# Reordered start-up loads, constants and weight splits, and a rescheduled opening of the output projection

A Trainium2 kernel in raw Bass, reviewed for correctness before it was run.

## The reference

~~~python
import jax, jax.numpy as jnp
from jax import lax
import numpy as np
D_MODEL = 2048
BATCH = 1
SEQ = 512
DEPTH = 1
PLE_DIM = 256
MLA_HEADS = 8
QK_NOPE = 128
QK_ROPE = 64
V_HEAD = 128
Q_LORA = 512
KV_LORA = 256
ROPE_THETA = 10000.0
Q_BLOCK = 128
SGU_GROUPS = 8
SGU_GROUP_DIM = 128
CHUNK = 128
MLA_WIDTH = MLA_HEADS * V_HEAD
SGU_WIDTH = SGU_GROUPS * SGU_GROUP_DIM
MIX_WIDTH = MLA_WIDTH + SGU_WIDTH
OFF_CKV = Q_LORA
OFF_KR = Q_LORA + KV_LORA
OFF_U = OFF_KR + QK_ROPE
OFF_V = OFF_U + SGU_WIDTH
IN_COLS = OFF_V + SGU_WIDTH
PEER_HEADS = 8
PEER_KEYS = 128
PEER_QDIM = 256
PEER_TOPK = 16
N_EXPERTS = PEER_KEYS * PEER_KEYS
EPS = 1e-6
kernel_name = "hymba_mla_sgu_peer_ple_block"
def rmsnorm(x, g):
    xf = x.astype(jnp.float32)
    y = xf * lax.rsqrt(jnp.mean(xf * xf, axis=-1, keepdims=True) + EPS)
    return (y * g.astype(jnp.float32)).astype(x.dtype)
def layernorm(x, g, b):
    xf = x.astype(jnp.float32)
    mu = jnp.mean(xf, axis=-1, keepdims=True)
    xc = xf - mu
    y = xc * lax.rsqrt(jnp.mean(xc * xc, axis=-1, keepdims=True) + EPS)
    return (y * g.astype(jnp.float32) + b.astype(jnp.float32)).astype(x.dtype)
def rope(x, pos):
    half = x.shape[-1] // 2
    freqs = ROPE_THETA ** (-jnp.arange(half, dtype=jnp.float32) / half)
    ang = pos.astype(jnp.float32)[..., None] * freqs
    cos = jnp.cos(ang)[:, :, None, :]
    sin = jnp.sin(ang)[:, :, None, :]
    xf = x.astype(jnp.float32)
    x1, x2 = xf[..., :half], xf[..., half:]
    out = jnp.concatenate([x1 * cos - x2 * sin, x2 * cos + x1 * sin], axis=-1)
    return out.astype(x.dtype)
def causal_block_attention(q, k, v):
    B, S, H, Dq = q.shape
    nb = S // Q_BLOCK
    scale = Dq ** -0.5
    qb = jnp.moveaxis(q.reshape(B, nb, Q_BLOCK, H, Dq), 1, 0)
    k_pos = jnp.arange(S)
    def one(args):
        q_blk, start = args
        s = jnp.einsum('bqhd,bkhd->bhqk', q_blk, k, preferred_element_type=jnp.float32) * scale
        q_pos = start + jnp.arange(Q_BLOCK)
        mask = k_pos[None, :] <= q_pos[:, None]
        s = jnp.where(mask[None, None], s, -jnp.inf)
        pr = jax.nn.softmax(s, axis=-1)
        return jnp.einsum('bhqk,bkhd->bqhd', pr.astype(v.dtype), v)
    starts = jnp.arange(nb) * Q_BLOCK
    out = lax.map(one, (qb, starts))
    return jnp.moveaxis(out, 0, 1).reshape(B, S, H, v.shape[-1])
def mla(c_q, c_kv, k_r, pos, g_cq, w_uq, g_ckv, w_ukv):
    B, S, _ = c_q.shape
    q = (rmsnorm(c_q, g_cq) @ w_uq).reshape(B, S, MLA_HEADS, QK_NOPE + QK_ROPE)
    kv = (rmsnorm(c_kv, g_ckv) @ w_ukv).reshape(B, S, MLA_HEADS, QK_NOPE + V_HEAD)
    q_nope, q_rope = q[..., :QK_NOPE], rope(q[..., QK_NOPE:], pos)
    k_nope, v = kv[..., :QK_NOPE], kv[..., QK_NOPE:]
    k_rope = rope(k_r[:, :, None, :], pos)
    q = jnp.concatenate([q_nope, q_rope], axis=-1)
    k = jnp.concatenate([k_nope, jnp.broadcast_to(k_rope, (B, S, MLA_HEADS, QK_ROPE))], axis=-1)
    o = causal_block_attention(q, k, v)
    return o.reshape(B, S, MLA_WIDTH)
def chunked_sgu(u, v, g_ln, b_ln, w_s, b_s):
    B, S, _ = u.shape
    nc = S // CHUNK
    u = jax.nn.gelu(u).reshape(B, nc, CHUNK, SGU_GROUPS, SGU_GROUP_DIM)
    v = layernorm(jax.nn.gelu(v).reshape(B, S, SGU_GROUPS, SGU_GROUP_DIM), g_ln, b_ln)
    v = v.reshape(B, nc, CHUNK, SGU_GROUPS, SGU_GROUP_DIM)
    w = w_s * jnp.tril(jnp.ones((CHUNK, CHUNK), dtype=w_s.dtype))[None]
    mixed = jnp.einsum('gts,bcsgd->bctgd', w, v) + jnp.transpose(b_s)[None, None, :, :, None]
    return (u * mixed).reshape(B, S, SGU_WIDTH)
def peer(a, w_q, k1, k2, u_exp, v_exp):
    B, S, D = a.shape
    half = PEER_QDIM // 2
    q = (a @ w_q).reshape(B, S, PEER_HEADS, PEER_QDIM)
    s1 = jnp.einsum('bshd,hnd->bshn', q[..., :half], k1, preferred_element_type=jnp.float32)
    s2 = jnp.einsum('bshd,hnd->bshn', q[..., half:], k2, preferred_element_type=jnp.float32)
    t1, i1 = lax.top_k(s1, PEER_TOPK)
    t2, i2 = lax.top_k(s2, PEER_TOPK)
    cand = (t1[..., :, None] + t2[..., None, :]).reshape(B, S, PEER_HEADS, PEER_TOPK * PEER_TOPK)
    cand_idx = (i1[..., :, None] * PEER_KEYS + i2[..., None, :]).reshape(B, S, PEER_HEADS, PEER_TOPK * PEER_TOPK)
    top, sel = lax.top_k(cand, PEER_TOPK)
    experts = jnp.take_along_axis(cand_idx, sel, axis=-1)
    gates = jax.nn.softmax(top, axis=-1)
    nc = S // CHUNK
    def to_chunks(t):
        return jnp.moveaxis(t.reshape((B, nc, CHUNK) + t.shape[2:]), 1, 0)
    def one(args):
        a_c, e_c, g_c = args
        u_sel = jnp.take(u_exp, e_c, axis=0)
        h = jnp.einsum('bthkd,btd->bthk', u_sel, a_c, preferred_element_type=jnp.float32)
        w = (g_c * jax.nn.gelu(h)).astype(a_c.dtype)
        v_sel = jnp.take(v_exp, e_c, axis=0)
        return jnp.einsum('bthk,bthkd->btd', w, v_sel)
    out = lax.map(one, (to_chunks(a), to_chunks(experts), to_chunks(gates)))
    return jnp.moveaxis(out, 0, 1).reshape(B, S, D)
def setup_inputs(seed: int = 0) -> dict:
    key = jax.random.key(seed)
    ks = iter(jax.random.split(key, 40))
    def nrm(shape, scale):
        return jax.random.normal(next(ks), shape, dtype=jnp.float32) * scale
    def gain(shape):
        return 1.0 + nrm(shape, 0.02)
    L = DEPTH
    x = nrm((BATCH, SEQ, D_MODEL), 1.0)
    p = nrm((DEPTH, BATCH, SEQ, PLE_DIM), 1.0)
    positions = (jax.random.randint(next(ks), (BATCH, 1), 0, 4096, dtype=jnp.int32)
                 + jnp.arange(SEQ, dtype=jnp.int32)[None, :])
    return {
        "x": x,
        "p": p,
        "positions": positions,
        "g_mix": gain((L, D_MODEL)),
        "w_in": nrm((L, D_MODEL, IN_COLS), D_MODEL ** -0.5),
        "g_cq": gain((L, Q_LORA)),
        "w_uq": nrm((L, Q_LORA, MLA_HEADS * (QK_NOPE + QK_ROPE)), Q_LORA ** -0.5),
        "g_ckv": gain((L, KV_LORA)),
        "w_ukv": nrm((L, KV_LORA, MLA_HEADS * (QK_NOPE + V_HEAD)), KV_LORA ** -0.5),
        "g_ln_sgu": gain((L, SGU_GROUPS, SGU_GROUP_DIM)),
        "b_ln_sgu": nrm((L, SGU_GROUPS, SGU_GROUP_DIM), 0.02),
        "w_sgu": nrm((L, SGU_GROUPS, CHUNK, CHUNK), CHUNK ** -0.5),
        "b_sgu": gain((L, SGU_GROUPS, CHUNK)),
        "g_out_attn": gain((L, MLA_WIDTH)),
        "g_out_sgu": gain((L, SGU_WIDTH)),
        "w_out": nrm((L, MIX_WIDTH, D_MODEL), MIX_WIDTH ** -0.5),
        "g_ffn": gain((L, D_MODEL)),
        "w_peer_q": nrm((L, D_MODEL, PEER_HEADS * PEER_QDIM), D_MODEL ** -0.5),
        "peer_k1": nrm((L, PEER_HEADS, PEER_KEYS, PEER_QDIM // 2), (PEER_QDIM // 2) ** -0.5),
        "peer_k2": nrm((L, PEER_HEADS, PEER_KEYS, PEER_QDIM // 2), (PEER_QDIM // 2) ** -0.5),
        "peer_u": nrm((L, N_EXPERTS, D_MODEL), D_MODEL ** -0.5),
        "peer_v": nrm((L, N_EXPERTS, D_MODEL), PEER_HEADS ** -0.5),
        "g_ple": gain((L, D_MODEL)),
        "w_ple_gate": nrm((L, D_MODEL, D_MODEL), D_MODEL ** -0.5),
        "w_ple_proj": nrm((L, PLE_DIM, D_MODEL), PLE_DIM ** -0.5),
        "g_final": gain((D_MODEL,)),
    }
def reference(x, p, positions, g_mix, w_in, g_cq, w_uq, g_ckv, w_ukv, g_ln_sgu, b_ln_sgu,
              w_sgu, b_sgu, g_out_attn, g_out_sgu, w_out, g_ffn, w_peer_q, peer_k1, peer_k2,
              peer_u, peer_v, g_ple, w_ple_gate, w_ple_proj, g_final):
    h = x
    for i in range(DEPTH):
        z = rmsnorm(h, g_mix[i]) @ w_in[i]
        c_q = z[..., :OFF_CKV]
        c_kv = z[..., OFF_CKV:OFF_KR]
        k_r = z[..., OFF_KR:OFF_U]
        u = z[..., OFF_U:OFF_V]
        v = z[..., OFF_V:]
        o_attn = rmsnorm(mla(c_q, c_kv, k_r, positions, g_cq[i], w_uq[i], g_ckv[i], w_ukv[i]),
                         g_out_attn[i])
        o_sgu = rmsnorm(chunked_sgu(u, v, g_ln_sgu[i], b_ln_sgu[i], w_sgu[i], b_sgu[i]),
                        g_out_sgu[i])
        h = h + jnp.concatenate([o_attn, o_sgu], axis=-1) @ w_out[i]
        h = h + peer(rmsnorm(h, g_ffn[i]), w_peer_q[i], peer_k1[i], peer_k2[i], peer_u[i], peer_v[i])
        gate = jax.nn.sigmoid(rmsnorm(h, g_ple[i]) @ w_ple_gate[i])
        h = h + gate * (p[i] @ w_ple_proj[i])
    return rmsnorm(h, g_final)
_drawn_inputs = setup_inputs
def setup_inputs(seed=0):
    import zlib
    import numpy as np
    out = dict(_drawn_inputs(seed))
    spreads = {}
    factors = {'g_cq': 3.633,
     'g_ckv': 2.765,
     'g_ln_sgu': 23.554,
     'b_ln_sgu': 25.01,
     'b_sgu': 16.718,
     'g_out_attn': 10.805,
     'g_out_sgu': 11.006,
     'g_ffn': 10.756,
     'g_ple': 64.0,
     'g_final': 7.494}
    for name, (base, spread) in spreads.items():
        noise = np.random.default_rng([zlib.crc32(name.encode()), seed]).standard_normal(out[name].shape)
        drawn = base * np.exp(spread * noise) if base else spread * noise
        out[name] = __import__('jax').numpy.asarray(drawn.astype(out[name].dtype))
    for name, factor in factors.items():
        out[name] = (out[name] * factor).astype(out[name].dtype)
    return out
~~~

## The kernel before

This version passed the check below.

Parts that the change does not touch are left out, as marked.

~~~python
import math
import concourse.bass as bass
from concourse import mybir
from contextlib import ExitStack, contextmanager
P = 128
T = 512
NT = T // P
D = 2048
KD = D // P
HEADS = 8
ROPE_D = 64
QL, KVL = 512, 256
KQ, KKV = QL // P, KVL // P
SGU_TILES = 8
TOPK = 16
KEYS = 128
EPS = 1e-6
GROUP = 4
NGROUPS = KEYS // GROUP
TB = 32
NTB = T // TB
QUADS = T // 4
PRE_GROUPS = 14
NPRE = PRE_GROUPS * GROUP
BEATS = T // 16
Q_CHUNKS = 2 * HEADS
GATES_AT = Q_CHUNKS + 3
SCALE = float(128 + ROPE_D) ** -0.5
PI = math.pi
PI_BELOW = 3.1415925
# ... lines 31 to 37 left out
ROUND = 12582912.0
PEER_SLOTS = [1] * (NPRE - Q_CHUNKS) + [4] * (NPRE - GROUP) + [1, 4] * (KEYS - NPRE) + [4] * GROUP
STREAM = [("v", [1, 1, 1, 4] * 2), ("c", [1] * 7), ("u", [1] * 8), ("uq", [4] * 3), ("ukv", [8] * 2),
          ("out", [1] * 16), ("pq", [1] * 4 * HEADS), ("peer", PEER_SLOTS), ("proj", [8] * 2), ("gate", [1] * 16)]
S0 = {}
CUM = {-2: 0, -1: 0}
# ... lines 44 to 49 left out
NSLOTS = _n
GAINS = {}
# ... lines 52 to 55 left out
NGAINS = _c
# ... lines 57 to 72 left out
def trunk_layer(nc, a, stream, out, gates_dram, pre_dram):
    F, R, U32, I32 = mybir.dt.float32, mybir.dt.float32r, mybir.dt.uint32, mybir.dt.int32
    ACT = mybir.ActivationFunctionType
    ALU = mybir.AluOpType
    AX = mybir.AxisListType.X
    base = (nc.sbuf_base + 31) // 32 * 32
    KB = 1024
# ... lines 80 to 151 left out
    smax = at("smax", [32], F, C0 + 14 * KB + 864)
    nbias = at("nbias", [32], F, C0 + 14 * KB + 992)
    rsum = at("rsum", [32], F, C0 + 14 * KB + 1120)
    rinv = at("rinv", [32], F, C0 + 14 * KB + 1248)
    held = at("held", [1], F, C0 + 14 * KB + 1376)
    rtok = at("rtok", [NT], F, C0 + 14 * KB + 1408)
    ctx = ExitStack()
    with ctx:
        ps = ctx.enter_context(nc.psum_tensor("ps", [P, 8, 512], F))
        def sem(name):
            return ctx.enter_context(nc.semaphore(name))
        x_loaded = [sem(f"x_loaded{i}") for i in range(8)]
        consts_loaded = sem("consts_loaded")
        rows_loaded, perm_loaded = sem("rows_loaded"), sem("perm_loaded")
        raw_loaded = [sem(f"raw_loaded{i}") for i in range(2)]
        hi_ready, lo_ready, tile_done = sem("hi_ready"), sem("lo_ready"), sem("tile_done")
        dve_step, act_step, pool_step = sem("dve_step"), sem("act_step"), sem("pool_step")
        consts_ready = sem("consts_ready")
        causal_built = sem("causal_built")
        sq_ready, sq_added, sum_done, mean_ready, root_ready, rstd_ready = (
            sem("sq_ready"), sem("sq_added"), sem("sum_done"), sem("mean_ready"), sem("root_ready"), sem("rstd_ready"))
        act_scaled, act_hi, act_lo = sem("act_scaled"), sem("act_hi"), sem("act_lo")
        v_gelu, ln_var, ln_std, v_ready, u_gelu = sem("v_gelu"), sem("ln_var"), sem("ln_std"), sem("v_ready"), sem("u_gelu")
        c_copied, c_scaled = sem("c_copied"), sem("c_scaled")
        mix_done, sgu_ready = sem("mix_done"), sem("sgu_ready")
# ... lines 177 to 206 left out
        N_SQ = {}
# ... lines 208 to 210 left out
            _at += k
        NORMS = {n: i for i, n in enumerate(N_SQ)}
        N_SC = {}
        _at = 0
        for name, k in (("mix", 16), ("cq", 4), ("ckv", 2), ("sgu", 8), ("attn", 8), ("ffn", 16), ("ple", 16)):
            N_SC[name] = _at
            _at += k
        @block.sync
        def _(sp):
            def load(n, src, parity):
                sp.wait_ge(lo_ready, n - 1)
                sp.dma_start(raw[parity][:, :], src).then_inc(raw_loaded[parity], 16)
            sp.dma_start(raw[0][:, :], stream["v"][0, :, :]).then_inc(raw_loaded[0], 16)
            for i in range(8):
                sp.dma_start(hT[:, 2 * i:2 * i + 2, :], a["x"][:, 2 * i:2 * i + 2, :]).then_inc(x_loaded[i], 16)
                if i == 1:
                    sp.dma_start(raw[1][:, :], stream["v"][1, :, :]).then_inc(raw_loaded[1], 16)
            for name in ("v", "c", "u", "uq", "ukv"):
                for j in range(len(dict(STREAM)[name])):
                    if S0[name] + j >= 2:
                        load(S0[name] + j, stream[name][j, :, :], (S0[name] + j) % 2)
            with sp.Fori(0, 8) as i:
                for j in range(2):
                    load(S0["out"] + 2 * i + j, stream["out"][2 * i + j, :, :], j)
            def store_chunk(c, b):
                sp.wait_ge(gelu_done, c + 1)
                sp.dma_start(pre_dram[c, :, :], ut[b][:, :]).then_inc(pre_stored[b], 16)
            def load_head(h):
                n = S0["pq"] + 4 * h
# ... lines 240 to 249 left out
            def store_gates(t, b):
                sp.wait_ge(gquad_copied, 8 * t + 8)
                sp.dma_start(gates_dram[t, :, :, :], gstage[b][:, :, :]).then_inc(gates_stored[b], 16)
            def load_gates(g, b):
                sp.dma_start(gtile[b][:, :, :, :],
                             gates_dram[:, :, bass.ts(g, GROUP), :].rearrange("b p i t -> p b i t")).then_inc(gates_loaded[b], 16)
            def load_chunk(c, b):
                if isinstance(c, int) and c < GROUP:
                    sp.wait_ge(pre_stored[b], (c - b) * 8 + 16)
                if not (isinstance(c, int) and c < 2):
                    sp.wait_ge(act_wlo, c - 1)
                sp.dma_start(tmp[b][:, :], pre_dram[c, :, :]).then_inc(pre_loaded[b], 16)
            for c in range(Q_CHUNKS, GATES_AT + 5):
                load(n0 + c, stream["pu"][c, :, :], c % 2)
# ... lines 264 to 273 left out
            for c in range(GATES_AT + 1 + BEATS, NPRE + 2):
# ... lines 275 to 279 left out
                if c == GATES_AT + 2 + BEATS:
                    for b in range(2):
                        sp.wait_ge(gates_stored[b], 16 * (NTB // 2))
                    load_gates(0, 0)
                    load_chunk(0, 0)
                    load_chunk(1, 1)
                    load_gates(1, 1)
                if c == NPRE:
                    load_chunk(2, 0)
                    load_chunk(3, 1)
            def load_prepared(g, b, first=False, last=False):
                for j in range(GROUP):
                    k = GROUP * (g - 1) + j + 2
                    if not (last and j >= 2):
                        load(n0 + NPRE + k, stream["pv"][k, :, :], j % 2)
                    if j == 0 and not first:
                        sp.wait_ge(act_gated, GROUP * (g - 1))
                        load_gates(g, b)
                    load_chunk(GROUP * g + j, j % 2)
            for b in range(2):
                sp.wait_ge(pre_stored[b], 16 * (NPRE // 2))
            load_prepared(1, 1, first=True)
            with sp.Fori(0, PRE_GROUPS // 2 - 2) as i:
# ... lines 303 to 307 left out
            def load_group(g, b):
                for j in range(GROUP):
                    n = s0 + 8 * (g - PRE_GROUPS) + 2 * j
                    load(n, stream["pu"][GROUP * g + j, :, :], 0)
                    if j == 0:
                        sp.wait_ge(act_gated, GROUP * (g - 1))
                        load_gates(g, b)
                    load(n + 1, stream["pv"][GROUP * (g - 1) + j, :, :], 1)
            with sp.Fori(0, (NGROUPS - PRE_GROUPS) // 2) as i:
                for b in range(2):
                    load_group(2 * i + PRE_GROUPS + b, b)
            sp.wait_ge(act_gated, GROUP * (NGROUPS - 1))
            sp.dma_start(pRaw[:, :, :], a["p"]).then_inc(p_loaded, 16)
            for j in range(GROUP):
                load(S0["proj"] - GROUP + j, stream["pv"][GROUP * (NGROUPS - 1) + j, :, :], j % 2)
            for j in range(2):
                load(S0["proj"] + j, stream["proj"][j, :, :], j)
            with sp.Fori(0, 8) as i:
                for j in range(2):
                    load(S0["gate"] + 2 * i + j, stream["gate"][2 * i + j, :, :], j)
            for i in range(8):
                sp.wait_ge(out_ready, 2 * i + 2)
                sp.dma_start(out[:, 2 * i:2 * i + 2, :], hT[:, 2 * i:2 * i + 2, :]).then_inc(out_stored, 16)
            sp.wait_ge(out_stored, 16 * 8)
        @block.gpsimd
        def _(pool):
            for dst, src in ((gains[:, :], a["gains"]), (ident[:, :], a["consts"][:, 0:128]),
                             (iota[:, :], a["consts"][:, 128:256])):
                pool.dma_start(dst, src).then_inc(consts_loaded, 16)
            pool.dma_start(wsT[:, :, :], a["ws"]).then_inc(rows_loaded, 16)
            pool.dma_start(sgu_rows[:, :, :, :].rearrange("p a b c -> p (a b c)"),
                           a["rows"].partition_broadcast(P)).then_inc(rows_loaded, 16)
            nc.gpsimd.memset(ones[:, :], 1.0).then_inc(consts_ready, 1)
            nc.gpsimd.memset(ssum[:, 0:P], 0.0).then_inc(pool_step, 1)
            pool.wait_ge(pool_step, 1)
            nc.gpsimd.affine_select(out=ssum[:, 0:P], in_=ssum[:, 0:P], compare_op=ALU.is_ge, fill=-1e30,
                                    base=0, pattern=[[-1, P]], channel_multiplier=1).then_inc(causal_built, 1)
            pool.wait_ge(rows_loaded, 32)
            nc.gpsimd.affine_select(out=wsT[:, :, :], in_=wsT[:, :, :], compare_op=ALU.is_ge, fill=0.0,
                                    base=0, pattern=[[0, 8], [1, P]], channel_multiplier=-1).then_inc(consts_ready, 1)
            pool.wait_ge(act_lo, KD)
            pool.wait_ge(sq_ready, KD)
            pool.dma_start(perm[:, :], a["consts"][:, 256:384]).then_inc(perm_loaded, 16)
            pool.dma_start(freq[:, :], a["consts"][:, 384:386]).then_inc(perm_loaded, 16)
            pool.wait_ge(v_ready, 4)
            pool.dma_start(krT[:, :].bitcast(I32), a["pos"].partition_broadcast(P)).then_inc(pos_loaded, 16)
            pool.wait_ge(rope_ready, 5)
            pool.wait_ge(sgu_ready, 8)
            pool.wait_ge(act_lo, N_SC["sgu"])
            for i in range(4):
                pool.dma_start(hT[:, 4 * i:4 * i + 4, :], a["x"][:, 4 * i:4 * i + 4, :]).then_inc(x_again, 16)
            pool.wait_ge(act_lo, N_SC["ffn"])
            pool.dma_start(keys[:, :, :, :], a["keys"]).then_inc(keys_loaded, 16)
        @block.scalar
        def _(act):
            A = nc.scalar.activation
            def hi(n, parity, used):
                act.wait_ge(raw_loaded[parity], (n - parity) * 8 + 16)
                if not (isinstance(used, int) and used <= 0):
                    act.wait_ge(tile_done, used)
                A(wH[parity][:, :], raw[parity][:, :], ACT.Copy).then_inc(hi_ready, 1)
            def square(name, k, src):
                n = N_SQ[name] + k
                if not (isinstance(n, int) and n < 2):
                    act.wait_ge(sq_added, n - 1)
                A(sq[k0(k) % 2][:, :], src, ACT.Square).then_inc(sq_ready, 1)
            def root(name):
                act.wait_ge(mean_ready, NORMS[name] + 1)
                dst = rstd_of(name)
                A(dst[:, :], dst[:, :], ACT.Sqrt).then_inc(root_ready, 1)
            def split_hi(name, order, dst):
                for j, k in enumerate(order):
                    act.wait_ge(act_scaled, j + 1)
                    A(dst[:, k, :], tmp[j % 2][:, :], ACT.Copy).then_inc(act_hi, 1)
            def gain_hi(name, k):
                A(aH[:, k, :], hT[:, k, :], ACT.Copy, scale=gain(name, k)).then_inc(act_hi, 1)
            def k0(k):
                return k if isinstance(k, int) else 0
            act.wait_ge(consts_loaded, 48)
            A(identR[:, :], ident[:, :], ACT.Copy)
            act.wait_ge(causal_built, 1)
            A(causalR[:, :], ssum[:, 0:P], ACT.Copy).then_inc(consts_ready, 1)
            for k in range(KD):
                if k % 2 == 0:
                    act.wait_ge(x_loaded[k // 2], 16)
                gain_hi("mix", k)
                square("mix", k, hT[:, k, :])
                if k in (1, 3):
                    hi(k // 2, k // 2, 0)
            hi(2, 0, CUM[0])
            root("mix")
            for cb in range(2):
                for n in range(max(2, S0["v"] + 4 * cb), S0["v"] + 4 * cb + 4):
                    hi(n + 1, (n + 1) % 2, CUM[n - 1])
                if cb == 0:
                    act.wait_ge(tok_ready, 1)
                for tt in range(NT):
                    act.wait_ge(tile_done, 7 * cb + 4 + tt)
                    A(vtok[:, tt, cb * 512:cb * 512 + 512], ps[:, tt, :], ACT.Gelu_apprx_tanh,
                      scale=rtok[:, tt:tt + 1]).then_inc(v_gelu, 1)
            for j in range(7):
# ... lines 409 to 416 left out
            for m in range(8):
# ... lines 418 to 430 left out
                if m == 6:
                    act.wait_ge(c_scaled, KQ + KKV)
                    for k in range(KQ):
                        A(cqH[:, k, :], cT[:, k, :], ACT.Copy).then_inc(act_hi, 1)
                if m == 7:
                    act.wait_ge(angle_ready, 2)
# ... lines 437 to 440 left out
            for s in range(3):
                n = S0["uq"] + s
                hi(n + 1, (n + 1) % 2, CUM[n - 1])
                if s == 0:
                    for k in range(KKV):
                        A(ckvH[:, k, :], cT[:, KQ + k, :], ACT.Copy).then_inc(act_hi, 1)
                for m in range(4):
                    t = 4 * s + m
# ... lines 449 to 451 left out
                    act.wait_ge(tile_done, CUM[n - 1] + m + 1)
                    A(qT[:, t, :], ps[:, 4 + t % 4, :], ACT.Copy).then_inc(uq_copied, 1)
            for s in range(2):
                n = S0["ukv"] + s
                hi(n + 1, (n + 1) % 2, CUM[n - 1])
                for m in range(8):
                    act.wait_ge(tile_done, CUM[n - 1] + m + 1)
                    dst = kT[:, m, :] if s == 0 else vA[:, m % 4, 512 * (m // 4):512 * (m // 4) + 512]
                    A(dst, ps[:, 4 + m % 4, :], ACT.Copy).then_inc(kv_copied, 1)
                    if s == 0 and m == 1:
                        root("sgu")
            ITEMS = HEADS * NT
            for n in range(ITEMS + 3):
                if n < ITEMS:
                    w = P * (n % NT + 1)
                    act.wait_ge(nbias_ready, n + 1)
                    if n >= 2:
                        act.wait_ge(pt_done, n - 1)
                    A(prob[n % 2][:, 0:w], ps[:, n % 3, 0:w], ACT.Exp, bias=nbias[:, n:n + 1], scale=SCALE,
                      accum_out=rsum[:, n:n + 1]).then_inc(exp_done, 1)
                m = n - 2
                if 0 <= m < ITEMS:
                    w = P * (m % NT + 1)
                    act.wait_ge(pt_done, m + 1)
                    if m >= 2:
                        act.wait_ge(pv_done, m - 1)
                    A(probT[m % 2][:, 0:w], ps[:, 3 + m % 2, 0:w], ACT.Copy).then_inc(pt_copied, 1)
                if n >= 5 and (n - 5) % NT == 3:
                    h = (n - 5) // NT
# ... lines 481 to 487 left out
            for g in range(SGU_TILES):
                A(aH[:, 8 + g, :], mixT[:, 8 + g, :], ACT.Copy).then_inc(act_hi, 1)
                if g == 0:
                    act.wait_ge(o_copied, HEADS)
                    square("attn", HEADS - 1, mixT[:, HEADS - 1, :])
                if g == 6:
                    root("attn")
            split_hi("attn", range(8), aH)
            def mixed_square(i, j):
                act.wait_ge(h_mixed, 2 * i + j + 1)
                act.wait_ge(sq_added, N_SQ["ffn"] - 1 + 2 * i + j)
                A(sq[j][:, :], hT[:, 2 * i + j, :], ACT.Square).then_inc(sq_ready, 1)
            with act.Fori(0, 7) as i:
                for j in range(2):
                    hi(S0["out"] + 2 * i + j + 1, (j + 1) % 2, CUM[S0["out"] + j - 1] + 2 * i)
                    mixed_square(i, j)
            hi(S0["out"] + 15, 1, CUM[S0["out"] + 13])
            mixed_square(7, 0)
            hi(S0["out"] + 16, 0, CUM[S0["out"] + 14])
            for k in range(KD - 1):
                act.wait_ge(a_read, k + 1)
                gain_hi("ffn", k)
            mixed_square(7, 1)
            gain_hi("ffn", KD - 1)
            def gelu(uc, b):
                act.wait_ge(chunk_scaled, uc + 1)
                A(ut[b][:, :], ut[b][:, :], ACT.Gelu_apprx_tanh).then_inc(gelu_done, 1)
            def head(h, b, i, m, lead=lambda: None, exps=lambda: None):
# ... lines 516 to 518 left out
                for s in range(2):
                    act.wait_ge(tile_done, CUM[m + s] + 8 * i)
                    A(pqT[b][:, s, :], ps[:, s, :], ACT.Copy).then_inc(pq_copied, 1)
                    if s == 0:
                        hi(n + 2, 0, CUM[m] + 8 * i)
# ... lines 524 to 549 left out
            for r in range(3):
                act.wait_ge(hkT_done, r + 1)
                A(hk[:, r, :], ps[:, r, :], ACT.Copy).then_inc(hk_ready, 1)
            def gate_beat(t, b, i):
                c = GATES_AT + b
# ... lines 555 to 558 left out
                for q in range(4):
                    act.wait_ge(gquad_done, 4 * t + q + 1)
                    k = 16 * (b % 2) + 4 * q
                    A(gstage[b // 2][:, :, k:k + 4].rearrange("p i t -> p t i"),
                      ps[:, 2 + q, :].rearrange("p (t i) -> p t i", t=4), ACT.Copy).then_inc(gquad_copied, 1)
            for b in range(4):
                gate_beat(b, b, 0)
            with act.Fori(1, BEATS // 4) as i:
                for b in range(4):
                    gate_beat(4 * i + b, b, i)
            def weight_hi(uc, j, b, src):
                act.wait_ge(act_gated, uc + 1)
                A(actH[b][:, j, :], src[:, :], ACT.Copy).then_inc(act_whi, 1)
            for c in range(GATES_AT + BEATS, NPRE):
                pre_hi(c)
# ... lines 574 to 598 left out
            for j in range(GROUP):
                hi(last + j + 1, (j + 1) % 2, CUM[last + j - 1])
                if j == 0:
                    act.wait_ge(p_loaded, 16)
                    A(pH[:, :, :], pRaw[:, :, :], ACT.Copy).then_inc(p_hi, 1)
                for m in range(4):
                    act.wait_ge(h_acc, 16 * (NGROUPS - 1) + 4 * j + m + 1)
                    square("ple", 4 * j + m, hT[:, 4 * j + m, :])
                    gain_hi("ple", 4 * j + m)
            for s in range(2):
# ... lines 609 to 612 left out
                for m in range(8):
                    act.wait_ge(tile_done, CUM[n - 1] + m + 1)
                    A(projT[:, 8 * s + m, :], ps[:, 2 + m % 4, :], ACT.Copy).then_inc(proj_copied, 1)
            def gate_tile(i, j, last=False):
                if not last:
                    hi(S0["gate"] + 2 * i + j + 1, (j + 1) % 2, CUM[S0["gate"] + j - 1] + 2 * i)
# ... lines 619 to 632 left out
        def _(dve):
            V = nc.vector
            st = Steps(dve, dve_step)
            def hold():
                V.tensor_copy(held[:, :], ones[:, 0:1])
            def lo(n, parity):
                dve.wait_ge(hi_ready, n + 1)
                V.tensor_tensor(wL[parity][:, :], raw[parity][:, :], wH[parity][:, :].bitcast(F), ALU.subtract).then_inc(lo_ready, 1)
            def add_square(name, k, first=False, par=None):
                n = N_SQ[name] + k
                dve.wait_ge(sq_ready, n + 1)
                s = sq[k % 2 if par is None else par]
                if first:
                    if not (isinstance(n, int) and n == 0):
                        dve.wait_ge(sum_done, NORMS[name])
                    V.tensor_copy(ssum[:, :], s[:, :]).then_inc(sq_added, 1)
                else:
                    dve.wait_ge(sq_added, n)
                    V.tensor_tensor(ssum[:, :], ssum[:, :], s[:, :], ALU.add).then_inc(sq_added, 1)
            def mean_of(name, width, bank):
                dst = rstd_of(name)
                dve.wait_ge(sum_done, NORMS[name] + 1)
                V.tensor_scalar(dst[:, :], ps[:, bank, :], 1.0 / width, EPS, ALU.mult, ALU.add).then_inc(mean_ready, 1)
            def inverse_root(name, width, bank):
                mean_of(name, width, bank)
                invert(name)
            def invert(name):
                dst = rstd_of(name)
                dve.wait_ge(root_ready, NORMS[name] + 1)
                V.reciprocal(dst[:, :], dst[:, :]).then_inc(rstd_ready, 1)
                dve.wait_ge(rstd_ready, NORMS[name] + 1)
            def scale_split(name, tiles, hi_dst, lo_dst):
                def low(j):
                    dve.wait_ge(act_hi, N_SC[name] + j + 1)
                    k = tiles[j][0]
                    V.tensor_tensor(lo_dst[:, k, :], tmp[j % 2][:, :], hi_dst[:, k, :].bitcast(F), ALU.subtract).then_inc(act_lo, 1)
                for j, (k, src, g, r) in enumerate(tiles):
                    if j >= 2:
                        dve.wait_ge(act_lo, N_SC[name] + j - 1)
                    V.scalar_tensor_tensor(tmp[j % 2][:, :], src, g, r[:, :], ALU.mult, ALU.mult).then_inc(act_scaled, 1)
                    if j >= 1:
                        low(j - 1)
                low(len(tiles) - 1)
            def gain_lo(name, k):
                dve.wait_ge(act_hi, N_SC[name] + k + 1)
                V.scalar_tensor_tensor(aL[:, k, :], hT[:, k, :], gain(name, k), aH[:, k, :].bitcast(F),
                                       ALU.mult, ALU.subtract).then_inc(act_lo, 1)
            def token_rms(n, bank):
                dve.wait_ge(tok_done, n)
                V.tensor_copy(rtok[:, :], ps[:, bank, 0:NT]).then_inc(tok_ready, 1)
            for k in range(KD):
                gain_lo("mix", k)
                add_square("mix", k, first=k == 0)
                if k == 1:
                    lo(0, 0)
                if k == 3:
                    lo(1, 1)
            lo(2, 0)
            inverse_root("mix", D, 7)
            for n in range(3, 9):
                lo(n, n % 2)
                if n == 3:
                    token_rms(1, 7)
            dve.wait_ge(v_gelu, 8)
            dve.wait_ge(rows_loaded, 32)
            def layer_norm(t):
                dve.wait_ge(v_gelu, 5 + t)
# ... lines 700 to 717 left out
            for j in range(7):
# ... lines 719 to 722 left out
                dve.wait_ge(tile_done, CUM[n])
                V.tensor_tensor(cT[:, j, :], ps[:, 6 + j % 2, :], rstd[:, :], ALU.mult).then_inc(c_copied, 1)
                if j < 4:
                    add_square("cq", j, first=j == 0)
            def angle(dst, quarter):
                st.did(V.tensor_scalar(tmp[1][:, :], tmp[0][:, :], 1.0 / (2 * PI), quarter, ALU.mult, ALU.add))
                st.settle()
# ... lines 730 to 739 left out
                st.settle()
                V.tensor_scalar(dst[:, :], dst[:, :], -PI_BELOW, None, ALU.max).then_inc(angle_ready, 1)
            def scale_latent(name, k0, count):
                for k in range(count):
                    V.scalar_tensor_tensor(cT[:, k0 + k, :], cT[:, k0 + k, :], gain(name, k), rstdL[:, :],
                                           ALU.mult, ALU.mult).then_inc(c_scaled, 1)
            for m in range(8):
# ... lines 747 to 768 left out
                if m == 6:
                    for k in range(KQ):
                        dve.wait_ge(act_hi, N_SC["cq"] + k + 1)
                        V.tensor_tensor(cqL[:, k, :], cT[:, k, :], cqH[:, k, :].bitcast(F), ALU.subtract).then_inc(act_lo, 1)
                dve.wait_ge(tile_done, CUM[n])
                V.tensor_tensor(mixT[:, 8 + m, :], ps[:, 4 + m % 2, :], rstd[:, :], ALU.mult).then_inc(u_scaled, 1)
            for s in range(3):
                lo(S0["uq"] + s + 1, (S0["uq"] + s + 1) % 2)
                if s == 0:
                    for k in range(KKV):
                        dve.wait_ge(act_hi, N_SC["ckv"] + k + 1)
                        V.tensor_tensor(ckvL[:, k, :], cT[:, KQ + k, :], ckvH[:, k, :].bitcast(F), ALU.subtract).then_inc(act_lo, 1)
                if s == 2:
                    continue
# ... lines 783 to 797 left out
            add_square("sgu", 7)
            def rope(j, src, dst):
                st.did(V.tensor_tensor(tmp[0][:, :], src, cosT[:, :], ALU.mult))
                dve.wait_ge(swap_done, j + 1)
                st.did(V.tensor_tensor(tmp[1][:, :], ps[:, 2 + j % 2, :], sinT[:, :], ALU.mult))
                st.settle()
                V.tensor_tensor(dst, tmp[0][:, :], tmp[1][:, :], ALU.add).then_inc(rope_ready, 1)
            dve.wait_ge(trig_ready, 2)
            dve.wait_ge(sgu_ready, 8)
            rope(0, cT[:, 6, :], krT[:, :])
            lo(S0["ukv"] + 1, (S0["ukv"] + 1) % 2)
            inverse_root("sgu", 1024, 0)
            for j in range(4):
                dve.wait_ge(uq_copied, 9 + j)
                dve.wait_ge(rope_ready, 1 + j)
                rope(1 + j, qT[:, 8 + j, :], qT[:, 8 + j, :])
            for g in range(SGU_TILES):
                V.scalar_tensor_tensor(mixT[:, 8 + g, :], mixT[:, 8 + g, :], gain("sgu", g), rstdB[:, :],
                                       ALU.mult, ALU.mult).then_inc(sgu_scaled, 1)
            lo(S0["out"], 0)
            ITEMS = HEADS * NT
            for n in range(ITEMS + 1):
                if n < ITEMS:
                    w = P * (n % NT + 1)
                    dve.wait_ge(score_done, n + 1)
                    st.did(V.reduce_max(smax[:, n:n + 1], ps[:, n % 3, 0:w], AX))
                    st.settle()
                    V.tensor_scalar(nbias[:, n:n + 1], smax[:, n:n + 1], -SCALE, None, ALU.mult).then_inc(nbias_ready, 1)
                if n >= 1:
                    m = n - 1
                    w = P * (m % NT + 1)
                    dve.wait_ge(exp_done, m + 1)
                    st.did(V.reciprocal(rinv[:, m:m + 1], rsum[:, m:m + 1]))
                    st.settle()
                    V.tensor_scalar(prob[m % 2][:, 0:w], prob[m % 2][:, 0:w], rinv[:, m:m + 1], None, ALU.mult).then_inc(p_ready, 1)
# ... lines 833 to 838 left out
            def sgu_lo(g):
                dve.wait_ge(act_hi, N_SC["sgu"] + g + 1)
                V.tensor_tensor(aL[:, 8 + g, :], mixT[:, 8 + g, :], aH[:, 8 + g, :].bitcast(F), ALU.subtract).then_inc(act_lo, 1)
            sgu_lo(0)
            add_square("attn", HEADS - 1)
            for g in range(1, 5):
                sgu_lo(g)
            mean_of("attn", 1024, 7)
            for g in range(5, 7):
                sgu_lo(g)
            invert("attn")
            sgu_lo(7)
            scale_split("attn", [(k, mixT[:, k, :], gain("attn", k), rstd) for k in range(8)], aH, aL)
            dve.wait_ge(x_again, 64)
            def residual(i, j, last=False):
                if not last:
                    lo(S0["out"] + 2 * i + j + 1, (j + 1) % 2)
                dve.wait_ge(tile_done, CUM[S0["out"] + j] + 2 * i)
                V.tensor_tensor(hT[:, 2 * i + j, :], hT[:, 2 * i + j, :], ps[:, j, :], ALU.add).then_inc(h_mixed, 1)
            residual(0, 0)
            add_square("ffn", 0, first=True)
            residual(0, 1)
            add_square("ffn", 1)
            with dve.Fori(1, 7) as i:
                for j in range(2):
                    residual(i, j)
                    add_square("ffn", 2 * i + j, par=j)
            residual(7, 0)
            add_square("ffn", 14)
            lo(S0["out"] + 16, 0)
            for k in range(KD - 1):
                gain_lo("ffn", k)
            residual(7, 1, last=True)
            add_square("ffn", 15)
            gain_lo("ffn", KD - 1)
            KEY_STEPS, PAIR_STEPS = 39, 36
            units = [(s, t) for s in range(2) for t in range(NT)]
            def best_keys(h, b):
                def unit(s, t):
                    return ps[:, 2 + 2 * b + s, t * P:(t + 1) * P]
                dve.wait_ge(ps_done, 2 * h + 2)
                hold()
                for s, t in units:
                    st.did(V.max(top[:, s, t, 0:8], unit(s, t)))
                st.settle()
# ... lines 884 to 1117 left out
        def _(pe):
# ... lines 1119 to 1215 left out
            for s in range(2):
                n = S0["ukv"] + s
                pe.wait_ge(lo_ready, n + 1)
                if s == 0:
                    pe.wait_ge(act_lo, N_SC["ckv"] + KKV)
                for m in range(8):
                    if m < 4 and s == 0:
# ... lines 1223 to 1243 left out
            pe.wait_ge(rope_ready, 5)
            pe.wait_ge(mean_ready, NORMS["sgu"] + 1)
            ITEMS = HEADS * NT
            for n in range(ITEMS + 3):
                if n < ITEMS:
# ... lines 1249 to 1256 left out
                    mm(o, qT[r, 8 + h // 2, t], krT[r, 0:w], start=False, stop=False)
                    mm(ps[:, n % 3, t], identR[:, :], causalR[:, :], start=False, stop=True).then_inc(score_done, 1)
                m = n - 2
                if 0 <= m < ITEMS:
# ... lines 1261 to 1268 left out
                    ins.then_inc(pt_done, 1)
                m = n - 3
                if 0 <= m < ITEMS:
                    h, qt = divmod(m, NT)
                    pe.wait_ge(pt_copied, m + 1)
                    if qt == 0 and h >= 2:
                        pe.wait_ge(o_copied, h - 1)
                    for j in range(qt + 1):
                        s = slice(j * P, (j + 1) * P)
                        ins = mm(ps[:, 5 + h % 2, qt * P:(qt + 1) * P], vA[:, j, h * P:(h + 1) * P], probT[m % 2][:, s],
                                 start=j == 0, stop=j == qt)
                    ins.then_inc(pv_done, 1)
            for half in range(2):
                for j in range(2):
                    pe.wait_ge(lo_ready, S0["out"] + j + 1)
                    for i in range(8):
                        k = OUT_ORDER[8 * half + i]
                        if j == 0:
                            pe.wait_ge(act_lo, N_SC["sgu"] + 8 * half + i + 1)
                        w = slice(k * P, (k + 1) * P)
                        ins = three(ps[:, j, :], wH[j][:, w], wL[j][:, w], aH[:, k, :], aL[:, k, :],
                                    half == 0 and i == 0, half == 1 and i == 7)
                        if half == 0 and j == 0 and i == 2:
                            norm_sum("attn", 7)
                    if half == 1:
                        ins.then_inc(tile_done, 1)
            with pe.Fori(1, 7) as i:
                for j in range(2):
                    pe.wait_ge(h_mixed, 2 * i + j - 1)
                    tile(S0["out"] + 2 * i + j, j, j)
            pe.wait_ge(h_mixed, 13)
            tile(S0["out"] + 14, 0, 0)
            pe.wait_ge(h_mixed, 14)
            tile(S0["out"] + 15, 1, 1, after=lambda ins, j: ins.then_inc(a_read, 1))
            def scores(h, b):
                for s in range(2):
                    pe.wait_ge(pq_copied, 2 * h + s + 1)
                    for t in range(NT):
                        ts = slice(t * P, (t + 1) * P)
                        ins = mm(ps[:, 2 + 2 * b + s, ts], pqT[b][:, s, ts], keys[:, h, s, :], start=True, stop=True)
                    ins.then_inc(ps_done, 1)
            def u_slot(n, parity, uc, j, first=False, **more):
                if not first:
                    pe.wait_ge(chunk_scaled, uc - 1)
                tile(n, parity, 6 + j % 2, **more)
            def head_slots(h, b, waits=None):
                n = S0["pq"] + 4 * h
                for s in range(2):
# ... lines 1317 to 1320 left out
                    tile(n + s, s, s, waits=waits if s == 0 else None)
                    if waits is not None:
                        norm_sum("ffn", 4) if s == 0 else token_rms(NORMS["ffn"] + 1, 5)
                if isinstance(h, int):
# ... lines 1325 to 1331 left out
                for s in range(2):
                    u_slot(n + 2 + s, s, 2 * h + s, s, first=isinstance(h, int) and h == 0)
            head_slots(0, 0, waits=N_SC["ffn"])
            head_slots(1, 1)
            with pe.Fori(1, HEADS // 2) as i:
# ... lines 1337 to 1348 left out
            u_slot(n0 + c, c % 2, c, c)
            def gate_beat(t, b, first=False):
                def quad(_, q):
                    u = 4 * t + q
# ... lines 1353 to 1365 left out
            for c in range(GATES_AT + BEATS, NPRE):
                u_slot(n0 + c, c % 2, c, c)
            def v_slot(n, parity, g, q, b, first=False):
                pe.wait_ge(lo_ready, n + 1)
                if q == 0:
                    pe.wait_ge(act_wlo, GROUP * (g + 1))
# ... lines 1372 to 1419 left out
OUT_ORDER = list(range(8, 16)) + list(range(8))
def kernel(**inputs):
# ... lines 1422 to 1467 left out
    consts[:, 384:386] = np.tile(np.power(np.float32(10000.0), exponent).astype(np.float32), 4)[:, None]
# ... lines 1469 to 1471 left out
    aps = {k: nc.dram_tensor(k, x.shape, mybir.dt.from_np(x.dtype), kind="ExternalInput").ap() for k, x in arrays.items()}
    stream = {k[2:]: x for k, x in aps.items() if k.startswith("s_")}
    gates = nc.dram_tensor("gates", (NTB, KEYS, KEYS, TB), mybir.dt.float32, kind="Internal").ap()
    out = nc.dram_tensor("out", (P, KD, T), mybir.dt.float32, kind="ExternalOutput").ap()
    pre = nc.dram_tensor("pre", (NPRE, P, T), mybir.dt.float32, kind="Internal").ap()
# ... lines 1477 to 1480 left out
~~~

## The change

The change shortens two stalls. At the start, the gains arrive on the sync queue with their own semaphore, the first weight slot is split at once, and the identity and causal constants are converted a few tiles later, with the mask built in `rstd` instead of `ssum`. Around the output projection, the second weight slot is split during attention, so the tensor engine can feed both of the first two output tiles from each activation tile as soon as that tile is ready.

~~~diff
--- before.py
+++ after.py
@@ -160,9 +160,9 @@
         ps = ctx.enter_context(nc.psum_tensor("ps", [P, 8, 512], F))
         def sem(name):
             return ctx.enter_context(nc.semaphore(name))
         x_loaded = [sem(f"x_loaded{i}") for i in range(8)]
-        consts_loaded = sem("consts_loaded")
+        gains_loaded, consts_loaded = sem("gains_loaded"), sem("consts_loaded")
         rows_loaded, perm_loaded = sem("rows_loaded"), sem("perm_loaded")
         raw_loaded = [sem(f"raw_loaded{i}") for i in range(2)]
         hi_ready, lo_ready, tile_done = sem("hi_ready"), sem("lo_ready"), sem("tile_done")
         dve_step, act_step, pool_step = sem("dve_step"), sem("act_step"), sem("pool_step")
@@ -219,8 +219,9 @@
         def _(sp):
             def load(n, src, parity):
                 sp.wait_ge(lo_ready, n - 1)
                 sp.dma_start(raw[parity][:, :], src).then_inc(raw_loaded[parity], 16)
+            sp.dma_start(gains[:, :], a["gains"]).then_inc(gains_loaded, 16)
             sp.dma_start(raw[0][:, :], stream["v"][0, :, :]).then_inc(raw_loaded[0], 16)
             for i in range(8):
                 sp.dma_start(hT[:, 2 * i:2 * i + 2, :], a["x"][:, 2 * i:2 * i + 2, :]).then_inc(x_loaded[i], 16)
                 if i == 1:
@@ -330,18 +331,17 @@
                 sp.dma_start(out[:, 2 * i:2 * i + 2, :], hT[:, 2 * i:2 * i + 2, :]).then_inc(out_stored, 16)
             sp.wait_ge(out_stored, 16 * 8)
         @block.gpsimd
         def _(pool):
-            for dst, src in ((gains[:, :], a["gains"]), (ident[:, :], a["consts"][:, 0:128]),
-                             (iota[:, :], a["consts"][:, 128:256])):
+            for dst, src in ((ident[:, :], a["consts"][:, 0:128]), (iota[:, :], a["consts"][:, 128:256])):
                 pool.dma_start(dst, src).then_inc(consts_loaded, 16)
             pool.dma_start(wsT[:, :, :], a["ws"]).then_inc(rows_loaded, 16)
             pool.dma_start(sgu_rows[:, :, :, :].rearrange("p a b c -> p (a b c)"),
                            a["rows"].partition_broadcast(P)).then_inc(rows_loaded, 16)
             nc.gpsimd.memset(ones[:, :], 1.0).then_inc(consts_ready, 1)
-            nc.gpsimd.memset(ssum[:, 0:P], 0.0).then_inc(pool_step, 1)
+            nc.gpsimd.memset(rstd[:, 0:P], 0.0).then_inc(pool_step, 1)
             pool.wait_ge(pool_step, 1)
-            nc.gpsimd.affine_select(out=ssum[:, 0:P], in_=ssum[:, 0:P], compare_op=ALU.is_ge, fill=-1e30,
+            nc.gpsimd.affine_select(out=rstd[:, 0:P], in_=rstd[:, 0:P], compare_op=ALU.is_ge, fill=-1e30,
                                     base=0, pattern=[[-1, P]], channel_multiplier=1).then_inc(causal_built, 1)
             pool.wait_ge(rows_loaded, 32)
             nc.gpsimd.affine_select(out=wsT[:, :, :], in_=wsT[:, :, :], compare_op=ALU.is_ge, fill=0.0,
                                     base=0, pattern=[[0, 8], [1, P]], channel_multiplier=-1).then_inc(consts_ready, 1)
@@ -382,19 +382,22 @@
             def gain_hi(name, k):
                 A(aH[:, k, :], hT[:, k, :], ACT.Copy, scale=gain(name, k)).then_inc(act_hi, 1)
             def k0(k):
                 return k if isinstance(k, int) else 0
-            act.wait_ge(consts_loaded, 48)
-            A(identR[:, :], ident[:, :], ACT.Copy)
-            act.wait_ge(causal_built, 1)
-            A(causalR[:, :], ssum[:, 0:P], ACT.Copy).then_inc(consts_ready, 1)
+            act.wait_ge(gains_loaded, 16)
+            hi(0, 0, 0)
             for k in range(KD):
                 if k % 2 == 0:
                     act.wait_ge(x_loaded[k // 2], 16)
                 gain_hi("mix", k)
                 square("mix", k, hT[:, k, :])
-                if k in (1, 3):
-                    hi(k // 2, k // 2, 0)
+                if k == 3:
+                    hi(1, 1, 0)
+                if k == 5:
+                    act.wait_ge(consts_loaded, 32)
+                    A(identR[:, :], ident[:, :], ACT.Copy)
+                    act.wait_ge(causal_built, 1)
+                    A(causalR[:, :], rstd[:, 0:P], ACT.Copy).then_inc(consts_ready, 1)
             hi(2, 0, CUM[0])
             root("mix")
             for cb in range(2):
                 for n in range(max(2, S0["v"] + 4 * cb), S0["v"] + 4 * cb + 4):
@@ -461,8 +464,10 @@
                     if s == 0 and m == 1:
                         root("sgu")
             ITEMS = HEADS * NT
             for n in range(ITEMS + 3):
+                if n == 6:
+                    hi(S0["out"] + 1, 1, CUM[S0["out"] - 1])
                 if n < ITEMS:
                     w = P * (n % NT + 1)
                     act.wait_ge(nbias_ready, n + 1)
                     if n >= 2:
@@ -496,9 +501,12 @@
             def mixed_square(i, j):
                 act.wait_ge(h_mixed, 2 * i + j + 1)
                 act.wait_ge(sq_added, N_SQ["ffn"] - 1 + 2 * i + j)
                 A(sq[j][:, :], hT[:, 2 * i + j, :], ACT.Square).then_inc(sq_ready, 1)
-            with act.Fori(0, 7) as i:
+            mixed_square(0, 0)
+            hi(S0["out"] + 2, 0, CUM[S0["out"]])
+            mixed_square(0, 1)
+            with act.Fori(1, 7) as i:
                 for j in range(2):
                     hi(S0["out"] + 2 * i + j + 1, (j + 1) % 2, CUM[S0["out"] + j - 1] + 2 * i)
                     mixed_square(i, j)
             hi(S0["out"] + 15, 1, CUM[S0["out"] + 13])
@@ -679,13 +687,12 @@
                                        ALU.mult, ALU.subtract).then_inc(act_lo, 1)
             def token_rms(n, bank):
                 dve.wait_ge(tok_done, n)
                 V.tensor_copy(rtok[:, :], ps[:, bank, 0:NT]).then_inc(tok_ready, 1)
+            lo(0, 0)
             for k in range(KD):
                 gain_lo("mix", k)
                 add_square("mix", k, first=k == 0)
-                if k == 1:
-                    lo(0, 0)
                 if k == 3:
                     lo(1, 1)
             lo(2, 0)
             inverse_root("mix", D, 7)
@@ -816,8 +823,10 @@
                                        ALU.mult, ALU.mult).then_inc(sgu_scaled, 1)
             lo(S0["out"], 0)
             ITEMS = HEADS * NT
             for n in range(ITEMS + 1):
+                if n == 8:
+                    lo(S0["out"] + 1, 1)
                 if n < ITEMS:
                     w = P * (n % NT + 1)
                     dve.wait_ge(score_done, n + 1)
                     st.did(V.reduce_max(smax[:, n:n + 1], ps[:, n % 3, 0:w], AX))
@@ -849,14 +858,14 @@
             invert("attn")
             sgu_lo(7)
             scale_split("attn", [(k, mixT[:, k, :], gain("attn", k), rstd) for k in range(8)], aH, aL)
             dve.wait_ge(x_again, 64)
-            def residual(i, j, last=False):
-                if not last:
+            def residual(i, j, split=True):
+                if split:
                     lo(S0["out"] + 2 * i + j + 1, (j + 1) % 2)
                 dve.wait_ge(tile_done, CUM[S0["out"] + j] + 2 * i)
                 V.tensor_tensor(hT[:, 2 * i + j, :], hT[:, 2 * i + j, :], ps[:, j, :], ALU.add).then_inc(h_mixed, 1)
-            residual(0, 0)
+            residual(0, 0, split=False)
             add_square("ffn", 0, first=True)
             residual(0, 1)
             add_square("ffn", 1)
             with dve.Fori(1, 7) as i:
@@ -867,9 +876,9 @@
             add_square("ffn", 14)
             lo(S0["out"] + 16, 0)
             for k in range(KD - 1):
                 gain_lo("ffn", k)
-            residual(7, 1, last=True)
+            residual(7, 1, split=False)
             add_square("ffn", 15)
             gain_lo("ffn", KD - 1)
             KEY_STEPS, PAIR_STEPS = 39, 36
             units = [(s, t) for s in range(2) for t in range(NT)]
@@ -1277,22 +1286,19 @@
                         s = slice(j * P, (j + 1) * P)
                         ins = mm(ps[:, 5 + h % 2, qt * P:(qt + 1) * P], vA[:, j, h * P:(h + 1) * P], probT[m % 2][:, s],
                                  start=j == 0, stop=j == qt)
                     ins.then_inc(pv_done, 1)
-            for half in range(2):
+            pe.wait_ge(lo_ready, S0["out"] + 2)
+            for i in range(KD):
+                k = OUT_ORDER[i]
+                pe.wait_ge(act_lo, N_SC["sgu"] + i + 1)
+                w = slice(k * P, (k + 1) * P)
                 for j in range(2):
-                    pe.wait_ge(lo_ready, S0["out"] + j + 1)
-                    for i in range(8):
-                        k = OUT_ORDER[8 * half + i]
-                        if j == 0:
-                            pe.wait_ge(act_lo, N_SC["sgu"] + 8 * half + i + 1)
-                        w = slice(k * P, (k + 1) * P)
-                        ins = three(ps[:, j, :], wH[j][:, w], wL[j][:, w], aH[:, k, :], aL[:, k, :],
-                                    half == 0 and i == 0, half == 1 and i == 7)
-                        if half == 0 and j == 0 and i == 2:
-                            norm_sum("attn", 7)
-                    if half == 1:
+                    ins = three(ps[:, j, :], wH[j][:, w], wL[j][:, w], aH[:, k, :], aL[:, k, :], i == 0, i == KD - 1)
+                    if i == KD - 1:
                         ins.then_inc(tile_done, 1)
+                if i == 0:
+                    norm_sum("attn", 7)
             with pe.Fori(1, 7) as i:
                 for j in range(2):
                     pe.wait_ge(h_mixed, 2 * i + j - 1)
                     tile(S0["out"] + 2 * i + j, j, j)
~~~

## The check

The check is the build for the chip, then a run in the instruction-level simulator with its race detector on. The run must end, and the outputs must be finite and agree with the reference within bounds. The ways it can end:

A. it passes
B. a data race: two accesses to the same memory (SBUF, PSUM or DRAM) that nothing orders, a PSUM bank conflict among them
C. a semaphore race: a wait that different increments can meet, or an increment or clear that is not ordered with a wait and can change what the wait sees
D. deadlock or hang: instructions wait on each other for ever, whether the build finds the cycle, the simulator stops, or the run times out
E. NaN or inf turns up in an output or on the way
F. wrong values: finite, but they differ from the reference by more than the check allows
G. a read of memory that was never written or still holds another tile's data, or an access out of bounds
H. the build refuses the kernel: no space, an operand or instruction that the hardware rules do not allow, or a check of the builder such as low-precision accumulation
I. the chip stops the program with an error

## The review, before the run

**Causal mask in `rstd` (first risk).**
- Pool writes `rstd[:, 0:P]` and signals `causal_built`. ACT reads it at k == 5.
- The next writer is DVE in `mean_of("mix")`, after `add_square` for k = 15 has waited for `sq_ready` 16. ACT's squares 6 to 15 follow the mask copy in program order, so the read is finished by then.
- Leaving `ssum` was necessary: `add_square(..., first=True)` now writes `ssum` before ACT copies the mask.
- `rstd` stays live through the v, c and u phases beside `wsT`, the rows and `vtok`, so an early alias with those is implausible. Its address is not shown.

**Constants.**
- `consts_loaded` now totals 32, and ACT waits for 32.
- ACT waits for `gains_loaded` 16 before any `gain_hi`. DVE's first gain read follows `act_hi`.
- `consts_ready` still gets three increments. The delayed ACT increment depends only on loads, Pool, and the ACT/DVE square chain, so a PE wait on it cannot form a cycle.
- A hidden wait for `consts_loaded` 48 would hang. None is visible, and the old ACT wait covered later users transitively.

**Start order.** ACT issues hi(0), hi(1) at k == 3, then hi(2). DVE issues lo(0), lo(1) at k == 3, then lo(2). lo(0) needs only raw slot 0 and the gains, so nothing waits in a circle.

**Slot arithmetic.**
- v 8, c 7, u 8, uq 3 and ukv 2 put `S0["out"]` at 28, which is even.
- hi(29) waits for `raw_loaded[1]` ≥ 28·8+16 = 240. SP issues that load once `lo_ready` ≥ 28, that is after lo(27), which precedes DVE's attention loop.
- hi(29) also waits for `tile_done` ≥ CUM[27], so PE has finished with `wH[1]` and `wL[1]`.
- lo(29) at DVE n == 8 waits for `hi_ready` 30. ACT reaches n == 6 needing `nbias_ready` 6 and `pt_done` 4, both supplied by DVE iterations before n == 8. No deadlock.
- load(31) overwrites `raw[1]` only after `lo_ready` ≥ 30, so lo(29) has read it.

**Peeled trips.**
- ACT runs `mixed_square(0, 0)`, `hi(S0["out"] + 2, 0, CUM[S0["out"]])`, `mixed_square(0, 1)`, then Fori from 1, whose first hi is 31 with `tile_done` ≥ CUM[27]+2 = CUM[29].
- DVE skips the split in residual(0,0), runs lo(30) in residual(0,1), then lo(31) at i = 1.
- Each of hi and lo 28 to 44 occurs exactly once and in order.
- hi(30) follows h_mixed 1, which residual(0,0) gives without needing hi(30).
- The rename from `last` to `split` keeps residual(7,0) splitting slot 43 and residual(7,1) splitting nothing.

**PE opening.**
- `lo_ready` ≥ 30 is met during attention.
- `act_lo` ≥ 22+i+1 covers SGU tiles for i < 8 and attention tiles after that, matching `OUT_ORDER`.
- Each bank keeps its k order, with one start at i == 0 and one stop at i == 15.
- Banks 0 and 1 were already open together before. The Trainium skill's PSUM page limits a `first_mm` clear to its own bank, so interleaving them, with `norm_sum` in bank 7, is safe.

**Bank 1 reuse.** PE now writes bank 1 much earlier. The last score there is n = 31 (31 % 3 = 1), read by DVE's max and ACT's Exp. The first out matmul waits for `act_lo` 23, which comes from `sgu_lo(0)`. That follows DVE's loop and ACT's first SGU copy after its own loop, so both reads are ordered first.

**`norm_sum("attn", 7)` after i == 0.** It needs the eighth attention square. DVE adds that right after `sgu_lo(0)`, which PE already waited for. `mean_of` comes after `sgu_lo(4)`, so there is no cycle.

**Evacuation.**
- `tile_done` reaches CUM[28] after bank 0's last matmul and CUM[29] after bank 1's. DVE reads bank 0 while PE finishes bank 1.
- hi(30) overwrites `wH[0]` only after CUM[28], when slot 28's last read is over.

**Numerics.** Operands and per-bank accumulation order are unchanged.

**Least trust.** The SBUF map is hidden. `wH[1]` and `wL[1]` used to sit idle during attention, and an overlay of `prob` or `probT` there would now collide. The weight stream running through both parities right up to attention, and the attention statistics placed past `C0 + 14 * KB`, make that unlikely.

A 86%, B 5%, C 1%, D 4%, E 0.5%, F 2%, G 1%, H 0.4%, I 0.1%.

Forecast: A

## The result

The version passed the check.

## Which parts matter

Each of these was run through the same check:

- the change without its part at lines 334 to 389 (from `for dst, src in ((gains[:, :], a["gains"]), (ident[:, :], a["consts"][`) of the kernel before: failed with a data race ("RaceCondition: Single-core race (core 0) / WRITE(gains_130) without proper synchronization with prior op WRITE(gains_130) that updates gains_loaded to 16, but this WRITE only waited on gains_loaded >= 0. Both are SDMA packets (numbered per (queue, engine) ring, over the whole run, in the order their producers registered them): prior is packets on HWDGE queue of SP (qSPDynamicHW) engines 0,1,2,3,4,5,6,7,8,9,10,11,12,13,14,15 (#0 on engine 0); current is packets on SWDGE queue 0 (qPoolDynamic) engines 0,1,2,3,4,5,6,7,8,9,10,11,12,13,14,15 (#0 on engine 0):")

## Why

The full change passed, so every hazard below was ordered in that run. Only one part was run left out. The slips named for the other places are not run.

**Gains.** SP now issues `sp.dma_start(gains[:, :], a["gains"]).then_inc(gains_loaded, 16)`, and Pool's tuple no longer lists `gains`. Both edits are needed together. With the Pool and ACT part left out, two DMAs wrote the same tile and nothing ordered them. The tool named `WRITE(gains_130)` on Pool's queue, which had "only waited on gains_loaded >= 0", against the earlier one on SP's.

ACT reads gains after `act.wait_ge(gains_loaded, 16)`. DVE first reads them in `gain_lo`, after an `act_hi` increment from ACT. Two loads of 16 remain on `consts_loaded`, and ACT waits for 32, the full total. Keeping 48 there would have left ACT waiting for ever.

**Mask.** The copy to `causalR` moved to k == 5. By then DVE has already run `V.tensor_copy(ssum[:, :], s[:, :])` for k = 0, since ACT's square for k = 5 waits for `sq_added` 4. A mask left in `ssum` would have been overwritten, or raced with Pool's writes.

In `rstd`, Pool's writes precede `causal_built`, on which ACT waits. The first later write shown is `mean_of("mix", ...)`, reached only after DVE has waited for all 16 squares. ACT issues those for k = 6 to 15 after the mask copy.

**Slot 29.** The stream lists give 8 + 7 + 8 + 3 + 2 = 28 slots before "out".
- `hi(S0["out"] + 1, 1, CUM[S0["out"] - 1])` waits for `raw_loaded[1]` at 28·8 + 16 = 240, the fifteenth load of parity 1.
- SP may issue that load once `lo_ready` is 28, reached by lo(27), ahead of DVE's attention loop.
- The same line waits for CUM[27] tiles, so the last tile that used `wH[1]` and `wL[1]` is done.

In the loops, ACT places this split at n == 6 and DVE places `lo(S0["out"] + 1, 1)` at n == 8. ACT's Exp for n = 5 needs `nbias_ready` 6, which DVE gives at n = 5, three trips before the one in which it waits. Moving the DVE line to n == 0 would close a cycle: ACT would need later `nbias_ready` values from DVE, which would be waiting for ACT's split.

**Peeled trips.** ACT runs `hi(S0["out"] + 2, ...)` between the first two squares and starts its loop at 1 with slot 31. DVE skips the split in `residual(0, 0, split=False)`, splits slot 30 in `residual(0, 1)`, then slot 31 at i = 1. Each slot is split once per engine. Leaving the split in `residual(0, 0)` would count slot 29 twice and shift every later `lo_ready` wait by one.

**Output projection.** PE waits once for `lo_ready` 30, then for `act_lo` 22 + i + 1 per activation tile.
- Bank 1 is now written at i == 0. Its last score is n = 31 (31 mod 3 = 1), read by DVE and ACT inside their loops.
- `act_lo` 23 comes from `sgu_lo(0)`, which follows both loops, so those reads come first.
- Banks 0 and 1 each keep their k order, with one start and one stop. The Trainium skill's page "PSUM — Partial Sum Buffer" says a starting matmul clears written-bits in its own bank only, so neither start clears the other bank's bits.
- `tile_done` rises after bank 0's last product and again after bank 1's, so `hi(30)` overwrites `wH[0]` only after slot 28's last read.

**Not settled.** No run isolates the mask's move, the early split of slot 29 or the PE reordering. The SBUF map and the bodies of `rstd_of`, `three` and `norm_sum` are left out, so their safety rests on the pass. No time is shown, so any gain in speed is open.

## On a chip

The pass does not show that the start-up and output-projection stalls shrink on a chip; no timing is shown. DVE reads bank 0 while PE may still write bank 1, and accesses to different banks have been measured as clean on trn2. No chip run of this kernel is shown.

## The review in hindsight

The forecast was right. The deciding steps were the slot count to 28, the 240 on `raw_loaded[1]`, the tracing of the peeled trips, and the point that `act_lo` 23 follows both engines' attention loops.

There are two small flaws. It says `nbias_ready` 6 and `pt_done` 4 are "both supplied by DVE iterations before n == 8". `pt_done` is incremented by PE, in `ins.then_inc(pt_done, 1)`, and the PE lines that tie it to DVE's `p_ready` are left out. The conclusion stands, but that link was not shown.

It also checks only readers of `gains` and does not say that Pool's load had to be removed when SP's was added. That pairing is the one part a run shows to be necessary. The diff supported it: the same tile is the target of SP's new line and of Pool's deleted tuple entry.

Its open doubts, a hidden wait for 48, an alias of `rstd` and an overlay on `wH[1]`, did not show up in the run.

## What to carry to other kernels

When a load moves to another queue, check that the old issue is gone as well as that the new semaphore has its waits. Here, in the run that kept Pool's old load, the same tile written by two queues was reported as a race. The Trainium skill's page "DMA: Bandwidth & Descriptors" says DMAs are ordered by waiting on completion semaphores, so count the loads left on the old semaphore again and wait for their full total.
